# A change to a kernel

A Trainium2 kernel in Tile. Each change is traced through the code before it is run; then its result is given, and at the end why.

## The inputs

From the reference program:

~~~python
D_MODEL = 1024
BATCH = 1
SEQ = 128
DEPTH = 2
DEC_BATCH = 1
DEC_SEQ = 1024
PAST_LEN = 128
GRID_W = 64
POS_BASE = 10000.0
D_MIX = D_MODEL
W_GROUP = D_MIX // 4
N_DIR = 2
M_HEADS = 4
M_HD = W_GROUP // M_HEADS
M_CHUNK = 64
POOL_WINDOWS = (2, 4, 8, 16)
POOL_GC = W_GROUP // len(POOL_WINDOWS)
G_HEADS = 4
G_HD = W_GROUP // G_HEADS
G_CHUNK = 128
S_HEADS = 4
S_HD = W_GROUP // S_HEADS
S_GROUPS = 2
S_STATE = 128
S_CONV = 3
S_CHUNK = 64
D_FF = 2816
FFN_CONV = 3
ALPHA = (2 * DEPTH) ** 0.25
BETA = (8 * DEPTH) ** -0.25
LN_EPS = 1e-5
M_COLS = 4 * W_GROUP + 2 * N_DIR * M_HEADS
P_COLS = W_GROUP
G_COLS = 2 * W_GROUP
S_XBC = W_GROUP + 2 * S_GROUPS * S_STATE
S_COLS = W_GROUP + S_XBC + N_DIR * S_HEADS
D_IN = M_COLS + P_COLS + G_COLS + S_COLS
kernel_name = 'hybrid_mlstm_pool_gmlp_ssd_diffusion_step'
~~~

The reference program's inputs, by name, type and shape:

~~~text
x_prompt: float32 [1, 128, 1024]
x_sample: float32 [1, 1024, 1024]
state_mlstm_c: float32 [1, 2, 2, 4, 64, 64]
state_mlstm_n: float32 [1, 2, 2, 4, 64]
state_mlstm_m: float32 [1, 2, 2, 4]
state_ssd: float32 [1, 2, 2, 4, 64, 128]
c: float32 [1, 1024]
c_ctx: float32 [1024]
w_ada: float32 [2, 1024, 6144]
b_ada: float32 [2, 6144]
w_in: float32 [2, 1024, 2840]
b_igate: float32 [2, 2, 4]
b_fgate: float32 [2, 2, 4]
mlstm_norm_g: float32 [2, 256]
w_pool: float32 [2, 4, 64, 64]
pool_scale: float32 [2, 256]
w_spatial: float32 [2, 4, 128, 128]
b_spatial: float32 [2, 4, 128]
ssd_conv_w: float32 [2, 3, 768]
ssd_conv_b: float32 [2, 768]
ssd_dt_bias: float32 [2, 2, 4]
ssd_a_log: float32 [2, 2, 4]
ssd_d: float32 [2, 4]
ssd_norm_g: float32 [2, 256]
w_out: float32 [2, 1024, 1024]
ln1_g: float32 [2, 1024]
ln1_b: float32 [2, 1024]
ffn_w_up: float32 [2, 1024, 5632]
ffn_conv_w: float32 [2, 3, 5632]
ffn_conv_b: float32 [2, 5632]
ffn_w_down: float32 [2, 2816, 1024]
ln2_g: float32 [2, 1024]
ln2_b: float32 [2, 1024]
~~~

## The kernel

This version passes the check below. Parts that the changes do not touch are left out, as marked.

~~~python
import math
from contextlib import ExitStack
from itertools import chain
import concourse.bass as bass
import concourse.tile as tile
from concourse import mybir
from concourse._compat import with_exitstack
from concourse.masks import make_identity
F32 = mybir.dt.float32
F32R = mybir.dt.float32r
AF = mybir.ActivationFunctionType
ALU = mybir.AluOpType
ADD, SUB, MUL, MAX, MIN, POW = ALU.add, ALU.subtract, ALU.mult, ALU.max, ALU.min, ALU.pow
PS = bass.MemoryType.PSUM
P = 128
D = 1024
NL = 2
KD = D // P
NT = 9
CTX = 8
NCOL = 1160
NTOK = 1152
BLK = 386
HB = 290
HT = 2 * HB
AN = 1154
FF = 2816
NF = FF // P
EPS = 1e-5
WB = 4
ALPHA = (2 * NL) ** 0.25
NEG = -1e30
def hcol(i):
    return 2 + P * i if i < CTX else 1028
TOKP = (
# ... lines 36 to 39 left out
CONVP = (
# ... lines 41 to 45 left out
def kernel_body(ctx: ExitStack, tc: tile.TileContext, a, dump=None, layers=NL):
    nc = tc.nc
    V, S, G, T, Q = nc.vector, nc.scalar, nc.gpsimd, nc.tensor, nc.sync
    cp = ctx.enter_context(tc.tile_pool(name="const", bufs=1))
    hp = ctx.enter_context(tc.tile_pool(name="ht", bufs=1))
    wp = ctx.enter_context(tc.tile_pool(name="w", bufs=1))
    pp = ctx.enter_context(tc.tile_pool(name="psum", bufs=1, space=PS))
    def ps():
        return pp.tile([P, 512], F32, tag="ps", name="ps", bufs=5)
    def pf():
        return pp.tile([P, 512], F32, tag="pf", name="pf", bufs=3)
    def pool(name, side=None):
        return tc.tile_pool(name=name, bufs=1, side=side, reuse_waits="tile")
# ... lines 59 to 69 left out
    ident = cp.tile([P, P], F32, name="ident")
    make_identity(nc, ident)
    masks = cp.tile([P, 2, P], F32, name="masks")
# ... lines 73 to 77 left out
    pfac = cp.tile([P, 2, 7], F32, name="pfac")
# ... lines 79 to 82 left out
    half = cp.tile([P, 4], F32, name="half")
    V.memset(half, -0.5)
    HH = hp.tile([P, KD, NCOL], F32R, name="HH")
    HL = hp.tile([P, KD, NCOL], F32R, name="HL")
    PADS = ((0, 2), (1026, 1028), (1156, 1160))
    def zero_pads():
        for h in (HH, HL):
            for c0, c1 in PADS:
                G.memset(h[:, :, c0:c1].bitcast(F32), 0.0)
    zero_pads()
    condw = cp.tile([P, 2 * KD + 30], F32, name="condw")
# ... lines 94 to 97 left out
    pairs = cp.tile([P, 2], F32, name="pairs")
    V.tensor_reduce(pairs, ident.rearrange("p (q r) -> p r q", r=32)[:, 0:2, :], mybir.AxisListType.X, ADD)
    small = {}
    for l in range(layers):
        sp = cp.tile([P, 250], F32, name=f"pc{l}")
# ... lines 103 to 107 left out
    MF = [cp.tile([P, 2, 4, KD], F32, name=f"mf{l}") for l in range(layers)]
    def wprep(src, n=D, pl=None, eng=G, bufs=None):
        bufs = bufs or (KD - WB if pl else WB)
        hi = (pl or wp).tile([P, D], F32R, tag="wh", name="wh", bufs=bufs)
        lo = (pl or wp).tile([P, D], F32R, tag="wl", name="wl", bufs=bufs)
        raw = wp.tile([P, D], F32, tag="wr", name="wr", bufs=2)[:, :n]
        Q.dma_start(out=raw, in_=src)
        S.activation(hi[:, :n], raw, AF.Copy)
        eng.tensor_tensor(lo[:, :n], raw, hi.bitcast(F32)[:, :n], SUB)
        return hi, lo
    def mm(out, l, r, start, stop):
        T.matmul(out, l, r, start=start, stop=stop)
    def fm(out, w, c0, n, hold=None):
        wh, wl = w
        for k in range(KD):
            xh, xl = HH[:, k, c0:c0 + n], HL[:, k, c0:c0 + n]
            whk, wlk = wh[:, k * P:(k + 1) * P], wl[:, k * P:(k + 1) * P]
            b = T.matmul(out, whk, xh, start=k == 0, stop=False)
            if k == 0 and hold:
                hold(b)
            mm(out, whk, xl, False, False)
            mm(out, wlk, xh, False, k == KD - 1)
    def tm(out, i, slots, n, hold=None):
        c0 = hcol(i)
        for (wh, wl), k0, kn in slots:
            for q in range(kn):
                k = k0 + q
                xh, xl = HH[:, k, c0:c0 + P], HL[:, k, c0:c0 + P]
                b = T.matmul(out, xh, wh[:, q * n:(q + 1) * n], start=k == 0, stop=False)
                if k == 0 and hold:
                    hold(b)
                mm(out, xh, wl[:, q * n:(q + 1) * n], False, False)
                mm(out, xl, wh[:, q * n:(q + 1) * n], False, k == KD - 1)
    def bada(l, s):
        return small[l][:, 202 + 8 * s:202 + 8 * s + 8]
    SECT = {0: 0, 1: 1, 3: 2, 4: 3}
# ... lines 144 to 179 left out
    def rstd(out, var, scale=1.0):
        V.tensor_scalar(out, var, scale, EPS, MUL, ADD)
        G.tensor_tensor(out, out, half[:, 0:out.shape[-1]], POW)
    def stats(z, pl, bufs=2):
        st = pl.tile([P, 2, 6], F32, tag="st", name="st", bufs=2)
        for h in range(2):
            V.bn_stats(st[:, h, :], z[:, h * 512:(h + 1) * 512])
        mv = pl.tile([P, 2], F32, tag="mv", name="mv", bufs=max(bufs, 3))
        V.bn_aggr(mv, st.rearrange("p a b -> p (a b)"))
        rs = pl.tile([P, 1], F32, tag="rs", name="rs", bufs=bufs)
        rstd(rs, mv[:, 1:2])
        nm = pl.tile([P, 1], F32, tag="nm", name="nm", bufs=bufs)
        V.tensor_scalar(nm, mv[:, 0:1], rs, -1.0, MUL, MUL)
        return rs, nm, mv[:, 0:1]
    def stats_s(z, pl):
        junk = pl.tile([P, D], F32, tag="junk", name="junk")
        sums = pl.tile([P, 2], F32, tag="mv", name="sums", bufs=3)
        S.activation(junk, z, AF.Copy, accum_out=sums[:, 0:1])
        V.tensor_scalar(sums[:, 0:1], sums[:, 0:1], -1.0 / D, None, MUL)
        S.activation(junk, z, AF.Square, bias=sums[:, 0:1], accum_out=sums[:, 1:2])
        rs = pl.tile([P, 1], F32, tag="rs", name="rs", bufs=2)
        rstd(rs, sums[:, 1:2], 1.0 / D)
        nm = pl.tile([P, 1], F32, tag="nm", name="nm", bufs=2)
        V.tensor_tensor(nm, sums[:, 0:1], rs, MUL)
        return rs, nm, sums[:, 0:1]
    def norm(out, z, rn):
        S.activation(out, z, AF.Identity, bias=rn[1], scale=rn[0])
    def to_ht(l, which, i, xh, pl, psf=None, both=False, dve=False, spill=None, hold=lambda b: b):
        c = 0 if i < CTX else 1
        sh, sc = MF[l][:, c, 2 * which, :], MF[l][:, c, 2 * which + 1, :]
        c0 = hcol(i)
        for h in range(2):
            ks = slice(4 * h, 4 * h + 4)
            hf = pl.tile([P, 4, P], F32, tag="hf", name="hf", bufs=4 if both else 2)
            p = (psf or ps)()
            for j in range(4):
                hold(T.transpose(p[:, j * P:(j + 1) * P], xh[:, (4 * h + j) * P:(4 * h + j + 1) * P], ident))
            for j in range(4):
                k = 4 * h + j
                pj = p[:, j * P:(j + 1) * P]
                if both:
                    S.activation(HH[:, k, c0:c0 + P], pj, AF.Identity, bias=sh[:, k:k + 1], scale=sc[:, k:k + 1])
                    V.tensor_scalar(hf[:, j, :], pj, sc[:, k:k + 1], sh[:, k:k + 1], MUL, ADD)
                elif dve and h:
                    V.tensor_scalar(hf[:, j, :], pj, sc[:, k:k + 1], sh[:, k:k + 1], MUL, ADD)
                else:
                    S.activation(hf[:, j, :], pj, AF.Identity, bias=sh[:, k:k + 1], scale=sc[:, k:k + 1])
            if not both:
                S.activation(HH[:, ks, c0:c0 + P], hf, AF.Copy)
            if spill is not None:
                S.dma_start(out=spill[:, ks, c0:c0 + P], in_=hf)
            G.tensor_tensor(HL[:, ks, c0:c0 + P], hf, HH.bitcast(F32)[:, ks, c0:c0 + P], SUB)
    def load_ta(l):
        return [(wprep(a["wta"][l, :, k0 * 280:(k0 + kn) * 280], kn * 280), k0, kn) for k0, kn in ((0, 3), (3, 3), (6, 2))]
    def view(t, shape):
        n = 1
        for s in shape[1:]:
            n *= s
        v = t[:, 0:n]
        ax = "abcd"[0:len(shape) - 1]
        if len(ax) > 1:
            v = v.rearrange(f"p ({' '.join(ax)}) -> p {' '.join(ax)}", **dict(zip(ax[1:], shape[2:])))
        return v
    def halves(t):
        return [t[:, 0:512], t[:, 512:D]]
    def open_layer(l):
        es = ExitStack()
        pl = es.enter_context(pool("gates", side="right"))
        rp = pl.tile([P, 548], F32, name="rp")
        Q.dma_start(out=rp, in_=a["prow"][l].partition_broadcast(P))
        bigs = lambda n: lambda shape, name: view(pl.tile([P, 2368], F32, tag=f"big{n}", name=name), shape)
        VX = bigs(0)([P, NT, 4, 65], "vx")
        V.memset(VX[:, :, :, 64:65], 1.0)
        GT = pl.tile([P, NT, 24], F32, name="gt")
        return es, rp, bigs, VX, GT
    def ta_tile(i, ta, rp, VX, GT, psf):
        p = psf()
        tm(p[:, 0:280], i, ta, 280)
        S.activation(VX[:, i, :, 0:64], p[:, 0:256].rearrange("p (h e) -> p h e", e=64), AF.Copy)
        V.tensor_tensor(GT[:, i, :], p[:, 256:280], rp[:, 0:24], ADD)
    lays, wqs = {0: open_layer(0)}, {}
    lay = lays[0]
    with ExitStack() as es:
        lp = es.enter_context(pool("entry"))
        posc = lp.tile([P, 512], F32, name="posc")
        for h in range(2):
            Q.dma_start(out=posc[h * 64:(h + 1) * 64, :], in_=a["posc"])
        def scratch(tag, n, dt=F32):
            return lp.tile([P, D], dt, tag=tag, name=tag, bufs=n)
# ... lines 269 to 276 left out
        def enter(i):
            x = scratch("x", 8)
            pin(Q.dma_start(out=x, in_=a["x_sample"][i * P:(i + 1) * P, :] if i < CTX else a["x_prompt"]))
            if i < CTX:
                p = pf()
                for h in range(2):
                    T.matmul(p, sel[:, i * P:(i + 1) * P], posr[:, h * 512:(h + 1) * 512], start=h == 0, stop=h == 1)
                V.tensor_tensor(x[:, 512:D], x[:, 512:D], posc, ADD)
                V.tensor_tensor(x[:, 0:512], x[:, 0:512], p, ADD)
            xs.append((x, stats(x, lp, bufs=NT)))
# ... lines 287 to 318 left out
    def layer(l):
# ... lines 320 to 324 left out
        def big(slot, shape, name):
            if slot == 0 or slot == 1 and l > 0:
                return bigs(slot)(shape, name)
            return view(mp.tile([P, 2368], F32, tag=f"big{slot}", name=name), shape)
# ... lines 329 to 332 left out
        def ada_tile(q):
            if q % 2:
                return mp.tile([P, 1, 512], F32, tag="wa", name="wa", bufs=2)[:, 0]
            return mp.tile([P, 512], F32, tag="th", name="wa", bufs=2)
        ada = ada_pe(l, (2, 3, 4), ada_tile, lambda: ada_tile(1))
        def tick(n):
            for _ in range(n):
                next(ada, None)
        y = GT[:, :, 8:24]
        DT = mp.tile([P, NT, 16], F32, name="dt")
        GC = mp.tile([P, NT, 4, 2, 8], F32, name="gc")
# ... lines 344 to 360 left out
        XX = gx[:, 0:5].rearrange("p a b -> p (a b)").rearrange("p (a i c) -> p a i c", a=2, c=40)
# ... lines 362 to 373 left out
        LFR, IGR, BR, MR, RR, RM = R1[:, 0, :], R1[:, 1, :], R2[:, 0, :], R2[:, 1, :], R3[:, 0, :], R3[:, 1, :]
# ... lines 375 to 386 left out
        MIN_ = mp.tile([40, NT], F32, tag="min", name="min_")
# ... lines 388 to 406 left out
        RL = mp.tile([40, NT], F32, tag="rl", name="rl")
# ... lines 408 to 413 left out
        MO = mp.tile([40, 2], F32, tag="mo", name="mo")
# ... lines 415 to 421 left out
        WCR = mp.tile([40, NT], F32, tag="wcr", name="wcr")
# ... lines 423 to 426 left out
        WCM = mp.tile([P, 2, 2, NT], F32, name="wcm")
        WCS = mp.tile([P, 2, 4, NT], F32, name="wcs")
# ... lines 429 to 443 left out
        if dump is not None:
            dump("gc", GC.rearrange("p a b c d -> p (a b c d)"))
            dump("dt", DT.rearrange("p a b -> p (a b)"))
        def fm_block(w, j, pieces, dst, scale=1.0):
            p = pf()
            fm(p[:, 0:BLK], w, BLK * j, BLK)
            for c0, c1, t0 in pieces:
                S.activation(dst[:, t0:t0 + c1 - c0], p[:, c0:c1], AF.Copy, scale=scale)
            tick(1)
        QT, KT = big(1, [P, 2, NTOK], "qt"), big(2, [P, 2, NTOK], "kt")
# ... lines 454 to 461 left out
        def tok(i):
            return slice(i * P, (i + 1) * P)
        def bc(ap, shape):
            return ap.to_broadcast(shape)
        def decay(i, ty, d):
            e = mp.tile([P, 4, P], F32, tag="e", name="e", bufs=3)
            Q.dma_start(out=e, in_=rb_d[l][i, ty, d].partition_broadcast(P))
            G.tensor_tensor(e, e, masks[:, d].unsqueeze(1).to_broadcast([P, 4, P]), ADD)
            for h in range(4):
                S.activation(e[:, h, :], e[:, h, :], AF.Exp, bias=GC[:, i, 0, d, 4 * ty + h:4 * ty + h + 1])
            return e
        def mlstm_a(MS):
            Q.dma_start(out=MS[:, 0, :, 0, :], in_=a["sm_c"][l, :, :, 0, :])
            Q.dma_start(out=MS[:, 7, :, 1, :], in_=a["sm_c"][l, :, :, 1, :])
            for i in range(NT):
# ... lines 477 to 479 left out
                kt = mp.tile([P, 256], F32, tag="kt", name="kt", bufs=3)
                S.activation(kt, p[:, 0:256], AF.Copy)
                vw = mp.tile([P, 2, 4, 65], F32, tag="t2", name="vw", bufs=2)
# ... lines 483 to 490 left out
                if i == CTX:
                    co = mp.tile([P, 260], F32, tag="hn", name="co")
# ... lines 493 to 508 left out
        def mlstm_b(MS, i):
# ... lines 510 to 514 left out
            ns = mp.tile([P, 2, 4, 65], F32, tag="t2", name="ns", bufs=2)
# ... lines 516 to 541 left out
            rd = mp.tile([P, 2, 4], F32, tag="rd", name="rd", bufs=2)
# ... lines 543 to 545 left out
            hn = mp.tile([P, 2, 4, 64], F32, tag="hn", name="hn")
            G.tensor_tensor(hn, ns[:, :, :, 0:64], rd.unsqueeze(3).to_broadcast([P, 2, 4, 64]), MUL)
            hs = mp.tile([P, 256], F32, tag="hs", name="hs", bufs=2)
            V.tensor_tensor(hs, hn[:, 0].rearrange("p a b -> p (a b)"), hn[:, 1].rearrange("p a b -> p (a b)"), ADD)
            st = mp.tile([P, 4, 6], F32, tag="hst", name="hst", bufs=2)
            mv = mp.tile([P, 4, 2], F32, tag="hmv", name="hmv", bufs=2)
# ... lines 552 to 555 left out
            rs = mp.tile([P, 4], F32, tag="hrs", name="hrs", bufs=2)
# ... lines 557 to 578 left out
        def pooling():
            PL = big(4, [P, 2, 1176], "pl")
# ... lines 581 to 592 left out
            PB = big(5, [P, 2, N0], "pb")
# ... lines 594 to 616 left out
        def pool_mix():
            wpl = mp.tile([P, 2, P], F32, tag="wpl", name="wpl")
            Q.dma_start(out=wpl, in_=a["w_pool"][l])
            (PL, PB), = pooled
            for m in range(2):
                for s0, n, t0 in ((8, 512, 0), (520, 512, 512), (1040, P, 1024)):
                    p = pf()
                    T.matmul(p[:, 0:n], wpl[:, m, :], PL[:, m, s0:s0 + n], start=True, stop=True)
                    S.activation(PB[:, m, t0:t0 + n], p[:, 0:n], AF.Copy, scale=sp[:, 24 + m:25 + m])
                Q.dma_start(out=pl_d[l][:, m, :], in_=PB[:, m, 0:NTOK])
            yield
        def gmlp_u():
            for m in range(2):
                w = wprep(a["wfm"][l, 12 + m])
                for j, pieces in TOKP:
                    p = pf()
                    fm(p[:, 0:BLK], w, BLK * j, BLK)
                    g = mp.tile([P, BLK], F32, tag="t2", name="gu", bufs=2)
                    S.activation(g, p[:, 0:BLK], AF.Copy)
                    for c0, c1, t0 in pieces:
                        Q.dma_start(out=gu_d[l][:, m, t0:t0 + c1 - c0], in_=g[:, c0:c1])
                    yield
        def gmlp_v():
            wsp = mp.tile([P, 4, P], F32, name="wsp")
            Q.dma_start(out=wsp, in_=a["w_sp"][l])
            bsp = mp.tile([P, 2, P], F32, tag="wpl", name="bsp")
# ... lines 643 to 647 left out
            for i in range(NT + 1):
                if i < NT:
                    p = pf()
                    tm(p[:, 0:256], i, tg, 256)
                    st = mp.tile([P, 6], F32, tag="gst", name="gst", bufs=2)
                    mv = mp.tile([P, 2], F32, tag="gmv", name="gmv", bufs=2)
                    rs = mp.tile([P, 1], F32, tag="grs", name="grs", bufs=2)
# ... lines 655 to 657 left out
                    vn = mp.tile([P, 256], F32, tag="hs", name="vn", bufs=2)
                    V.tensor_scalar(vn, p[:, 0:256], mv[:, 0:1], rs, SUB, MUL)
                if prev is not None:
                    gu = mp.tile([P, 2, P], F32, tag="kt", name="gut", bufs=3)
# ... lines 662 to 667 left out
                    b = mp.tile([P, 2, P], F32, tag="kt", name="gb", bufs=3)
# ... lines 669 to 674 left out
        def run(g, n=1):
            for _ in range(n):
                next(g, None)
        def conv_bx():
            BT, XS = big(5, [P, 2, NTOK], "bt"), big(4, [P, 2, NTOK], "xs")
            ssd_in.extend((BT, XS))
            for m in range(2):
                yield from fm_conv(6 + m, 2 + m, BT[:, m, :])
            for m in range(2):
                yield from fm_conv(4 + m, m, XS[:, m, :])
# ... lines 685 to 687 left out
        MS = big(3, [P, 8, 2, 2, 65], "ms")
# ... lines 689 to 701 left out
        BT, XS = ssd_in
        CT = big(2, [P, 2, NTOK], "ct")
        WSD = mp.tile([P, NT, 2, 4], F32, name="wsd")
        DTS = DT[:, :, 8:16].rearrange("p i (d h) -> p i d h", d=2)
        V.tensor_tensor(WSD, GC[:, :, 2, :, 4:8], DTS, MUL)
        XT = big(3, [P, NT, 256], "xt")
        SS = [big(0, [P, 8, 256], "sf"), big(1, [P, 8, 256], "sb")]
        for d in range(2):
            Q.dma_start(out=SS[d][:, 7 * d, :], in_=a["s_ssd"][l, d])
        def ssd_s(i, bt, xw):
# ... lines 712 to 716 left out
            if i == CTX:
                so = mp.tile([P, 512], F32, tag="hn", name="so")
# ... lines 719 to 721 left out
            if i < 7:
                S.activation(SS[0][:, i + 1, :].rearrange("p (g x) -> p g x", g=2), uv[:, :, 0, :], AF.Copy)
            if i > 0:
                S.activation(SS[1][:, i - 1, :].rearrange("p (g x) -> p g x", g=2), uv[:, :, 1, :], AF.Copy)
        def ssd_a():
            prev = None
            for i in range(NT + 1):
                if i < NT:
                    p = ps()
                    for m in range(2):
                        T.transpose(p[:, m * P:(m + 1) * P], BT[:, m, tok(i)], ident)
                        T.transpose(p[:, (2 + m) * P:(3 + m) * P], XS[:, m, tok(i)], ident)
                    bt = mp.tile([P, 256], F32, tag="kt", name="btk", bufs=3)
                    S.activation(bt, p[:, 0:256], AF.Copy)
                    S.activation(XT[:, i, :], p[:, 256:512], AF.Copy)
                    xw = mp.tile([P, 2, 4, 64], F32, tag="t2", name="xw", bufs=2)
                    G.tensor_tensor(xw, XT[:, i, :].rearrange("p (h e) -> p h e", h=4).unsqueeze(1).to_broadcast([P, 2, 4, 64]),
                                    WSD[:, i].unsqueeze(3).to_broadcast([P, 2, 4, 64]), MUL)
                if prev is not None:
                    ssd_s(i - 1, *prev)
                prev = bt, xw
                yield
            for i in range(7):
                for d, cur, nxt in ((0, i, i + 1), (1, 7 - i, 6 - i)):
                    t = mp.tile([P, 4, 64], F32, tag="hs", name="sst", bufs=2)
                    V.tensor_tensor(t, SS[d][:, cur, :].rearrange("p (h e) -> p h e", h=4),
                                    WCS[:, d, :, cur].unsqueeze(2).to_broadcast([P, 4, 64]), MUL)
                    V.tensor_tensor(SS[d][:, nxt, :], SS[d][:, nxt, :], t.rearrange("p h e -> p (h e)"), ADD)
        def pair(i):
            return YP[:, i % 4]
        def ssd_e(i):
            e, e1 = [decay(i, 1, d) for d in range(2)]
            for d, x in enumerate((e, e1)):
                G.tensor_tensor(x, x, DTS[:, i, d].unsqueeze(2).to_broadcast([P, 4, P]), MUL)
            V.tensor_tensor(e, e, e1, ADD)
            g = ps()
            for q in range(2):
                T.matmul(g[:, q * P:(q + 1) * P], BT[:, q, tok(i)], CT[:, q, tok(i)], start=True, stop=True)
            ev = e.rearrange("p (g h) t -> p g h t", g=2)
            V.tensor_tensor(ev,
                            g[:, 0:256].rearrange("p (g t) -> p g t", g=2).unsqueeze(2).to_broadcast([P, 2, 2, P]),
                            ev, MUL)
            return e
        def ssd_y(i, e):
            py = ps()
            for h in range(4):
                T.matmul(py[:, h * 64:(h + 1) * 64], e[:, h, :], XT[:, i, h * 64:(h + 1) * 64], start=True, stop=True)
            xd = pair(i)[:, 1].rearrange("p (h e) -> p h e", h=4)
            V.tensor_tensor(xd, XT[:, i, :].rearrange("p (h e) -> p h e", h=4),
                            dsk.unsqueeze(2).to_broadcast([P, 4, 64]), MUL)
            xf = pair(i)[:, 1]
            V.tensor_tensor(xf, xf, py[:, 0:256], ADD)
            if i < CTX:
                pi = ps()
                for d in range(2):
                    for q in range(2):
                        T.matmul(pi[:, d * 256 + q * P:d * 256 + (q + 1) * P], CT[:, q, tok(i)],
                                 SS[d][:, i, q * P:(q + 1) * P], start=True, stop=True)
                yi = mp.tile([P, 2, 4, 64], F32, tag="hn", name="yi")
                V.tensor_tensor(yi, pi.rearrange("p (d h e) -> p d h e", d=2, h=4),
                                GC[:, i, 1, :, 4:8].unsqueeze(3).to_broadcast([P, 2, 4, 64]), MUL)
                V.tensor_tensor(xd, xd, yi[:, 0], ADD)
                V.tensor_tensor(xd, xd, yi[:, 1], ADD)
        def load_gates():
            return [(wprep(a["wto"][l, :, s * D:(s + 1) * D]), 2 * s, 2) for s in range(4)]
        def gate_mm(i, to):
            p = pf()
            tm(p, i, to, 512, pin)
            return p
        def gate_a(i, p):
            ym = pair(i)[:, 0]
            th = (mp.tile([P, 1, 512], F32, tag="wa", name="th", bufs=2)[:, 0] if i % 2 else
                  mp.tile([P, 512], F32, tag="th", name="th", bufs=2))
            pg = [mp.tile([P, 2, P], F32, tag="kt", name="pg", bufs=3) for _ in range(2)]
            Q.dma_start(out=ym, in_=ym_d[l][i])
            Q.dma_start(out=pg[0], in_=pl_d[l][:, :, tok(i)])
            Q.dma_start(out=pg[1], in_=gu_d[l][:, :, tok(i)])
            S.activation(th, p, AF.Tanh, scale=0.5)
            V.scalar_tensor_tensor(ym, th[:, 0:256], 1.0, ym, ADD, MUL)
            zz = th[:, 256:512]
            V.scalar_tensor_tensor(zz, zz, 1.0, p[:, 256:512], ADD, MUL)
            return zz, pg
        def gate_b(i, zz, pg):
            c0 = hcol(i)
            ym, ysr = pair(i)[:, 0], pair(i)[:, 1]
            V.tensor_tensor(ysr, ysr, zz, MUL)
            ssq = mp.tile([P, 2], F32, tag="ssq", name="ssq", bufs=2)
            for g in range(2):
                V.scalar_tensor_tensor(zz[:, 0:P], ysr[:, g * P:(g + 1) * P], 1.0, ysr[:, g * P:(g + 1) * P],
                                       MUL, MUL, accum_out=ssq[:, g:g + 1])
            rs = mp.tile([P, 2], F32, tag="srs", name="srs", bufs=2)
            rstd(rs, ssq, 1.0 / 512)
            for g in range(2):
                V.scalar_tensor_tensor(ysr[:, g * P:(g + 1) * P], ysr[:, g * P:(g + 1) * P], rs[:, g:g + 1],
                                       ng_s[:, g * P:(g + 1) * P], MUL, MUL)
            q = ps()
            for j in range(4):
                src = ym if j < 2 else ysr
                T.transpose(q[:, j * P:(j + 1) * P], src[:, (j % 2) * P:(j % 2 + 1) * P], ident)
            qv = q.rearrange("p (k t) -> p k t", k=4)
            S.activation(HH[:, 0:4, c0:c0 + P], qv, AF.Copy)
            V.tensor_tensor(HL[:, 0:4, c0:c0 + P], qv, HH.bitcast(F32)[:, 0:4, c0:c0 + P], SUB)
            for j in range(2):
                k = 4 + 2 * j
                S.activation(HH[:, k:k + 2, c0:c0 + P], pg[j], AF.Copy)
                (G if j else V).tensor_tensor(HL[:, k:k + 2, c0:c0 + P], pg[j], HH.bitcast(F32)[:, k:k + 2, c0:c0 + P], SUB)
        sa = ssd_a()
        cf = chain(fm_conv(8, 4, CT[:, 0, :], pin), fm_conv(9, 5, CT[:, 1, :], pin))
        for i in range(NT + 1):
            run(sa)
            if i % 3 < 2:
                run(cf)
            if i == 8:
                to = load_gates()
                p0 = gate_mm(0, to)
                e = {0: ssd_e(0)}
            tick(2)
        run(sa)
        tick(99)
        YP = big(4, [P, 4, 2, 256], "yp")
        ga = {}
        for i in range(NT + 1):
            if i + 1 < NT:
                e[i + 1] = ssd_e(i + 1)
            if i < NT:
                ga[i] = gate_a(i, gate_mm(i, to) if i else p0)
                ssd_y(i, e.pop(i))
            if i > 0:
                gate_b(i - 1, *ga.pop(i - 1))
        es.close()
        fs = ExitStack()
        op = fs.enter_context(pool("out"))
        ws = ExitStack()
        opw = ws.enter_context(pool("outw", side="right"))
        gb = {}
        def row(pl, tag, src, bufs=1):
            t = pl.tile([P, D], F32, tag=tag, name=tag, bufs=bufs)
            Q.dma_start(out=t, in_=src.partition_broadcast(P))
            return t
        wo = [wprep(a["wout"][l, k * P:(k + 1) * P, :], eng=V if k % 2 == 0 else G) for k in range(WB)]
        g1l = row(op, "g1", gate_d[l][0, 0], 2)
        g1c = row(op, "g1", gate_d[l][0, 1], 2)
        lng = row(op, "lng", a["lnp"][l, 0])
        lnb = row(op, "lnb", a["lnp"][l, 1])
        wo += [wprep(a["wout"][l, k * P:(k + 1) * P, :], pl=opw, eng=V if k % 2 == 0 else G) for k in range(WB, KD)]
        def project(i):
            c0 = hcol(i)
            p = [ps(), ps()]
            for k in range(KD):
                (wh, wl), xh, xl = wo[k], HH[:, k, c0:c0 + P], HL[:, k, c0:c0 + P]
                for x, w in ((xh, wh), (xh, wl), (xl, wh)):
                    for h in range(2):
                        mm(p[h], x, w[:, h * 512:(h + 1) * 512], k == 0 and w is wh and x is xh, k == KD - 1 and x is xl)
            return p
        def residual(i, p):
            g1 = g1l if i < CTX else g1c
            z = op.tile([P, D], F32, tag="z", name="z", bufs=3)
            x = op.tile([P, D], F32, tag="x", name="x", bufs=3)
            Q.dma_start(out=x, in_=xin[l][i * P:(i + 1) * P, :])
            for h in range(2):
                V.tensor_tensor(z[:, h * 512:(h + 1) * 512], p[h], g1[:, h * 512:(h + 1) * 512], MUL)
            V.scalar_tensor_tensor(z, x, ALPHA, z, MUL, ADD)
            return z, x, stats(z, op)
        def affine(i, z, x, rn):
            norm(x, z, rn)
            V.tensor_tensor(x, x, lng, MUL)
            (V if i >= 7 else G).tensor_tensor(x, x, lnb, ADD)
            Q.dma_start(out=xmid[l][i * P:(i + 1) * P, :], in_=x)
        NP = 2
        w0, u0 = {}, {}
        def row_tile(name="row"):
            return up_.tile([P, NCOL], F32, tag="row", name=name, bufs=6)
        def plain(f, j):
            if f not in w0:
                w0[f] = [wprep(a["wup"][l, f + NF * part], eng=G if f else V) for part in range(2)]
                u0[f] = row_tile("ug"), row_tile("uv")
            for part in range(2):
                p = pf()
                fm(p[:, 0:HB], w0[f][part], HB * j, HB)
                S.activation(u0[f][part][:, HB * j:HB * (j + 1)], p[:, 0:HB], AF.Copy)
        pq, st1 = {}, {}
        for i in range(NT + 2):
            if i < NT:
                pq[i] = project(i)
            if i == CTX:
                ws.close()
                us = ExitStack()
                up_ = us.enter_context(pool("up", side="right"))
            if 1 <= i <= NT:
                st1[i - 1] = residual(i - 1, pq[i - 1])
            if i == NT:
                plain(0, 0)
            if i >= 2:
                z, x, _ = st1[i - 2]
                rn2 = stats(x, op)
            if 1 <= i <= NT:
                affine(i - 1, *st1[i - 1])
            if i > NT:
                plain(0, 1)
                plain(0, 2)
                plain(1, 0)
            if i >= 2:
                norm(z, x, rn2)
                to_ht(l, 1, i - 2, z, op, pf if i < NT else ps, spill=hs_d[l],
                      **({"hold": pin} if i >= NT else {}))
        fs.close()
        ts = ExitStack()
        tpl = ts.enter_context(pool("tcomb"))
        def hi_lo(hi, lo, src, eng=V):
            S.activation(hi, src, AF.Copy)
            eng.tensor_tensor(lo, src, hi.bitcast(F32), SUB)
        def tbuf(n, dt=F32R):
            return tpl.tile([P, 2, HB], dt, tag=f"t{n}", name="tc", bufs=1)
        def sum_tile():
            return up_.tile([P, D], F32, tag="sw", name="sw")
        TC = {}
        def combos(b, r):
            t1, t2 = slice(HB * b, HB * (b + 1)), slice(HT + HB * b, HT + HB * (b + 1))
            for kp in range(2):
                n = 2 * b + kp
                ka, kb = slice(2 * kp, 2 * kp + 2), slice(4 + 2 * kp, 6 + 2 * kp)
                x2, x3, x4 = [tbuf(m, F32) for m in ((18, 19, 20), (21, 22, 23), (18, 19, 20), (22, 23))[n]] +                     ([view(sum_tile(), [P, 2, HB])] if n == 3 else [])
                x1 = r[:, ka]
                for dst, ks, t in ((x1, ka, t1), (x3, ka, t2), (x2, kb, t2), (x4, kb, t1)):
                    Q.dma_start(out=dst, in_=hs_d[l][:, ks, t])
                pin(V.tensor_tensor(x1, x3, x1, SUB))
                V.tensor_tensor(x3, x2, x3, SUB)
                V.tensor_tensor(x2, x2, x1, SUB)
                V.tensor_tensor(x4, x2, x4, SUB)
                for j, x, eng in ((0, x2, V), (1, x3, G), (2, x4, V)):
                    hi, lo = tbuf(6 * n + 2 * j), tbuf(6 * n + 2 * j + 1)
                    hi_lo(hi, lo, x, eng)
                    TC[j, b, kp] = hi, lo
        def cw(f, part):
            m = f + NF * part
            return sp[:, 26 + 4 * m:30 + 4 * m]
        def conv(f, ug, uv):
            t = []
            for part, u in ((0, ug), (1, uv)):
                c = cw(f, part)
                t.append(row_tile("cv"))
                o = t[part][:, 1:NCOL - 1]
                S.activation(o, u[:, 1:NCOL - 1], AF.Identity, scale=c[:, 1:2], bias=c[:, 3:4])
                yield
                V.scalar_tensor_tensor(o, u[:, 0:NCOL - 2], c[:, 0:1], o, MUL, ADD)
                V.scalar_tensor_tensor(o, u[:, 2:NCOL], c[:, 2:3], o, MUL, ADD)
                if part == 0:
                    S.activation(o, o, AF.Silu)
                yield
            g, v = (x[:, 2:2 + AN] for x in t)
            V.tensor_tensor(v, v, g, MUL)
            Q.dma_start(out=act_d[l][f], in_=v)
        def pieces(f, out):
            rg, rv = (wp.tile([P, D], F32, tag="wr", name="wr", bufs=2) for _ in range(2))
            Q.dma_start(out=rg, in_=a["wup"][l, f])
            Q.dma_start(out=rv, in_=a["wup"][l, f + NF])
            h0, h1 = slice(0, 512), slice(512, D)
            slots = []
            def put(src):
                n = len(out)
                if n % 2 == 0:
                    slots.append([wp.tile([P, D], F32R, tag=t, name=t, bufs=WB) for t in ("wh", "wl")])
                hi, lo = (x[:, h0 if n % 2 == 0 else h1] for x in slots[-1])
                hi_lo(hi, lo, src)
                out.append((hi, lo))
            yield
            s1, s4 = halves(sum_tile())
            G.tensor_tensor(s1, rv[:, h0], rv[:, h1], ADD)
            G.tensor_tensor(rv[:, h0], rg[:, h0], rv[:, h0], SUB)
            yield
            put(rg[:, h0])
            G.tensor_tensor(rg[:, h0], s1, rg[:, h0], SUB)
            yield
            put(rg[:, h0])
            G.tensor_tensor(s4, rg[:, h1], rg[:, h0], SUB)
            yield
            put(rg[:, h1])
            put(rv[:, h0])
            yield
            put(s1)
            yield
            put(rv[:, h1])
            put(s4)
        def product(out, w, xh, xl, first):
            wh, wl = w
            for k in range(4):
                ks = slice(k * P, (k + 1) * P)
                for n, (x, y) in enumerate(((wh, xh), (wh, xl), (wl, xh))):
                    T.matmul(out, x[:, ks], y[k], start=first and k + n == 0, stop=k == 3 and n == 2,
                             skip_group_check=not first)
        def seven(f, w, ug, uv):
            A, B, C, E = {}, {}, {}, {}
            s1, s2 = {}, {}
            cols = lambda k0, c0: [[[x[:, k0 + k, c:c + HB] for k in range(4)] for x in (HH, HL)] for c in (c0, c0 + HB)]
            x11, x21, x22, xt1 = cols(0, 0), cols(4, 0), cols(4, HT), cols(0, HT)
            t2, t3, t4 = ([[[TC[j, b, k // 2][h][:, k % 2] for k in range(4)] for h in range(2)] for b in range(2)]
                          for j in range(3))
            steps = ((A, x11, True), (B, t2, True), (A, x21, False), (B, t3, False), (C, xt1, True), (E, t4, True), (C, x22, False))
            for n, (bank, x, first) in enumerate(steps):
                for b in range(2):
                    if first:
                        bank[b] = (pf if bank is C else ps)()[:, 0:HB]
                    product(bank[b], w[n], *x[b], first)
                for b in range(2):
                    o1, o2 = slice(HB * b, HB * (b + 1)), slice(HT + HB * b, HT + HB * (b + 1))
                    q = bank[b]
                    if n == 0:
                        s1[b] = up_.tile([P, HB], F32, tag="s1", name="s1", bufs=2)
                        S.activation(s1[b], q, AF.Copy)
                    elif n == 1:
                        s2[b] = up_.tile([P, HB], F32, tag="s2", name="s2", bufs=2)
                        V.tensor_tensor(s2[b], q, s1[b], ADD)
                    elif n == 2:
                        S.activation(ug[:, o1], q, AF.Copy)
                    elif n == 3:
                        V.tensor_tensor(s1[b], q, s1[b], ADD)
                    elif n == 4:
                        V.tensor_tensor(uv[:, o2], q, s1[b], ADD)
                    elif n == 5:
                        V.tensor_tensor(uv[:, o1], s1[b], q, SUB)
                    else:
                        V.tensor_tensor(ug[:, o2], q, s2[b], ADD)
                yield
        nxt = []
        prep = pieces(NP, nxt)
        next(prep)
        plain(1, 1)
        plain(1, 2)
        t1s = [row_tile("hr").rearrange("p (k c) -> p k c", k=4) for b in range(2)]
        for b in range(2):
            combos(b, t1s[b])
        plain(0, 3)
        plain(1, 3)
        next(prep)
        for b in range(2):
            t2 = slice(HT + HB * b, HT + HB * (b + 1))
            hi_lo(HH[:, 0:4, t2], HL[:, 0:4, t2], t1s[b])
        for _ in range(2):
            next(prep, None)
        for _ in conv(0, *u0[0]):
            pass
        for _ in prep:
            pass
        cv = conv(1, *u0[1])
        groups = [[0, 1, 2], [3, 4, 5], [6, 7, 8, 9]] + [[10 + 3 * n, 11 + 3 * n, 12 + 3 * n] for n in range(4)]
        loaded = {}
        def act_split(f, r):
            hi, lo = (x[:, f % 8, :] for x in (HH, HL))
            hi_lo(hi[:, 2:2 + AN], lo[:, 2:2 + AN], r, G if f % 2 else V)
            return hi, lo
        def wdn(f, pl=None):
            return wprep(a["wdn"][l, f * P:(f + 1) * P, :], pl=pl, eng=G if f % 2 else V, bufs=3 if pl else WB)
        def ahead():
            def load(f):
                rows.append(row_tile("ar")[:, 0:AN])
                Q.dma_start(out=rows[-1], in_=act_d[l][f])
            rows, ws = [], []
            loaded[0] = [], ws
            load(0)
            yield
            load(1)
            yield
            ws.append(wdn(0))
            yield
            yield
            ws.append(wdn(1))
            loaded[0][0].append(act_split(0, rows[0]))
            yield
            loaded[0][0].append(act_split(1, rows[1]))
            load(2)
            yield
            ws.append(wdn(2))
            loaded[0][0].append(act_split(2, rows[2]))
        for f in range(NP, NF):
            ug, uv = row_tile("ug"), row_tile("uv")
            w, nxt = nxt, []
            prep = pieces(f + 1, nxt) if f + 1 < NF else ahead()
            for _ in seven(f, w, ug, uv):
                next(cv, None)
                next(prep, None)
            for _ in chain(cv, prep):
                pass
            cv = conv(f, ug, uv)
        for _ in cv:
            pass
        ts.close()
        us.close()
        es = ExitStack()
        aes = ExitStack()
        ap = aes.enter_context(pool("act", side="right"))
        cpool = es.enter_context(pool("accp"))
        ACC = cpool.tile([P, NT, D], F32, name="acc")
        tes = ExitStack()
        w2 = tes.enter_context(pool("w2"))
        rp = tes.enter_context(pool("ada"))
        def act_load(f):
            r = ap.tile([P, AN], F32, tag="row", name="ar", bufs=3)
            Q.dma_start(out=r, in_=act_d[l][f])
            return act_split(f, r)
        def down(fs_, acts, ws, i, mode):
            c0 = hcol(i)
            p = [ps(), ps()]
            n = len(fs_)
            for q in range(n):
                (ah, al), (wh, wl) = acts[q], ws[q]
                xh, xl = ah[:, c0:c0 + P], al[:, c0:c0 + P]
                for h in range(2):
                    mm(p[h], xh, wh[:, h * 512:(h + 1) * 512], q == 0, False)
                for h in range(2):
                    mm(p[h], xh, wl[:, h * 512:(h + 1) * 512], False, False)
                for h in range(2):
                    mm(p[h], xl, wh[:, h * 512:(h + 1) * 512], False, q == n - 1)
            for h in range(2):
                o = ACC[:, i, h * 512:(h + 1) * 512]
                if mode == "first":
                    S.activation(o, p[h], AF.Copy)
                elif mode == "add":
                    V.tensor_tensor(o, o, p[h], ADD)
            return p
        def wide():
            return rp.tile([P, D], F32, tag="wa", name="wa", bufs=3)
        twin = []
        def ada_tile(q):
            if q % 2 == 0:
                twin[:] = halves(wide())
            return twin[q % 2]
        ada = ada_pe(l, (5,), ada_tile, lambda: ada_tile(0))
        if l + 1 < layers:
            ada = chain(ada, ada_pe(l + 1, (0, 1), ada_tile, lambda: ada_tile(0)))
        def stage(gi):
            if gi < len(groups):
                pl = w2 if gi % 2 else None
                loaded[gi] = [act_load(f) for f in groups[gi]], [wdn(f, pl) for f in groups[gi]]
        for gi, fl in enumerate(groups):
            stage(gi + 1)
            at, ws = loaded.pop(gi)
            if gi < len(groups) - 2:
                for i in range(NT):
                    down(fl, at, ws, i, "first" if gi == 0 else "add")
                    if gi > 0:
                        next(ada, None)
                        next(ada, None)
                continue
            if gi == len(groups) - 2:
                for _ in ada:
                    pass
                g2 = None
                for i in range(NT):
                    down(fl, at, ws, i, "add")
                    if i in (0, CTX):
                        g2 = rp.tile([P, D], F32, tag="g2", name="g2")
                        Q.dma_start(out=g2, in_=gate_d[l][1, 0 if i < CTX else 1].partition_broadcast(P))
                    x = wide()
                    Q.dma_start(out=x, in_=xmid[l][i * P:(i + 1) * P, :])
                    G.tensor_tensor(ACC[:, i, :], ACC[:, i, :], g2, MUL)
                    V.scalar_tensor_tensor(ACC[:, i, :], x, ALPHA, ACC[:, i, :], MUL, ADD)
                continue
            tes.close()
            tes = ExitStack()
            tp = tes.enter_context(pool("ln2"))
            g2l = row(tp, "g2", gate_d[l][1, 0], 2)
            g2c = row(tp, "g2", gate_d[l][1, 1], 2)
            lng = row(tp, "lng", a["lnp"][l, 2])
            lnb = row(tp, "lnb", a["lnp"][l, 3])
            more = l + 1 < layers
            pq, rq = {}, {}
            for i in range(NT + 3):
                if i < NT:
                    pq[i] = down(fl, at, ws, i, None)
                if i == CTX:
                    aes.close()
                    zero_pads()
                    if more:
                        lay = lays[l + 1] = open_layer(l + 1)
                        ta = load_ta(l + 1)
                        wqs[l + 1] = [wprep(a["wfm"][l + 1, m]) for m in range(2)]
                if 1 <= i <= NT:
                    g2 = g2l if i < NT else g2c
                    o = ACC[:, i - 1, :]
                    for h in range(2):
                        hs = slice(h * 512, (h + 1) * 512)
                        z = tp.tile([P, 512], F32, tag="zr", name="zr", bufs=2)
                        V.tensor_tensor(z, pq[i - 1][h], g2[:, hs], MUL)
                        V.tensor_tensor(o[:, hs], o[:, hs], z, ADD)
                    rq[i - 1] = stats_s(o, tp) if i < CTX else stats(o, tp)
                if 2 <= i < NT + 2 and more:
                    rn2 = stats(ACC[:, i - 2, :], tp)
                if 1 <= i <= NT:
                    if more or i >= CTX:
                        rs, _, mean = rq[i - 1]
                        V.scalar_tensor_tensor(o, o, mean, lng, ADD if i < CTX else SUB, MUL)
                        V.scalar_tensor_tensor(o, o, rs, lnb, MUL, ADD)
                    else:
                        norm(o, o, rq[i - 1])
                        V.tensor_tensor(o, o, lng, MUL)
                        V.tensor_tensor(o, o, lnb, ADD)
                    r = slice((i - 1) * P, i * P)
                    Q.dma_start(out=xin[l + 1][r, :] if more else (a["y_lat"][r, :] if i <= CTX else a["y_ctx"]), in_=o)
                if 2 <= i < NT + 2 and more:
                    z = ACC[:, i - 2, :]
                    norm(z, z, rn2)
                    to_ht(l + 1, 0, i - 2, z, tp, pf, dve=i - 2 >= 5)
                if more and i >= NT:
                    for n in range(i - 2) if i == NT else (i - 3,):
                        ta_tile(n, ta, lay[1], lay[3], lay[4], ps)
        tes.close()
        es.close()
    for l in range(layers):
        layer(l)
def _layouts(x):
    import numpy as np
    L = NL
    f = lambda n: np.asarray(x[n])
    w_in = f("w_in")
    kp = lambda w: w.reshape(L, KD, P, w.shape[-1]).transpose(0, 2, 1, 3)
    fmt = lambda w: w.reshape(L, KD, P, -1, P).transpose(0, 3, 2, 1, 4).reshape(L, -1, P, D)
    sl = lambda s, n: w_in[:, :, s:s + n]
    r = {}
    r["wfm"] = fmt(np.concatenate([sl(0, 512), sl(2064, 768), sl(1040, 512)], -1))
    r["wta"] = kp(np.concatenate([sl(512, 256), sl(1024, 16), sl(2832, 8)], -1)).reshape(L, P, KD * 280)
    r["wto"] = kp(np.concatenate([sl(768, 256), sl(1808, 256)], -1)).reshape(L, P, KD * 512)
    r["wtg"] = kp(sl(1552, 256)).reshape(L, P, KD * 256)
    wo = f("w_out")
    wo = np.concatenate([wo[:, 0:256], wo[:, 768:1024], wo[:, 256:768]], 1)
    r["wout"] = wo
    r["wup"] = fmt(f("ffn_w_up"))
    r["wdn"] = f("ffn_w_down")
# ... lines 1249 to 1272 left out
    def enc(n):
        ang = np.arange(n, dtype=np.float32)[:, None] * fr[None, :]
        return np.concatenate([np.sin(ang), np.cos(ang)], -1).astype(np.float32)
# ... lines 1276 to 1278 left out
_OUTS = {
# ... lines 1280 to 1285 left out
def kernel(**inputs):
# ... lines 1287 to 1291 left out
    for name, v in _layouts(inputs).items():
        arrays[f"in_{name}"] = v
        args[name] = nc.dram_tensor(f"in_{name}", v.shape, mybir.dt.from_np(v.dtype), kind="ExternalInput").ap()
    for name, shape in _OUTS.items():
        args[name] = nc.dram_tensor(f"out_{name}", shape, F32, kind="ExternalOutput").ap()
# ... lines 1297 to 1300 left out
    L = NL
# ... lines 1302 to 1312 left out
~~~

## The check

Each version is built for the chip and then run in the instruction-level simulator with its race detector on. The run must end, and the outputs must be finite and agree with the reference within bounds. A version can fail by a data race, a semaphore race, a deadlock, NaN or inf, wrong values, a read of memory that it has not written, or a refusal by the build. The simulator fills memory that was never written with NaN and refuses most reads of bytes that still belong to an earlier tile. Tile gives a tile its slot at its first write; tiles of one tag take their slots in the order in which the code first writes them, while other ready work may be reordered; a deadlock over slots is found when the kernel is built. The race detector takes semaphore waits and drains, with what follows from them, as order. Queue order serves between TensorE's matmuls and transposes, except in the row-tile case below; on another engine it does not order a compute instruction's write after an earlier compute instruction's read, whatever the distance. It also counts as data races, when nothing orders them, two engines on one PSUM bank and 32-partition quadrant, reads included; two matmuls from different row tiles of one tiling mode into one bank and quadrant; and two Pool instructions in which different Q7 cores both read or both write the same 16 partitions, the cores being counted from each operand's start partition. A wait on an engine's compute instruction covers its earlier compute instructions. Most reads of SBUF or PSUM bytes last written under another tensor's name are refused, padding included.

## Change 1, to the kernel above

~~~diff
--- before.py
+++ after.py
@@ -919,7 +919,6 @@
             if i > NT:
                 plain(0, 1)
                 plain(0, 2)
-                plain(1, 0)
             if i >= 2:
                 norm(z, x, rn2)
                 to_ht(l, 1, i - 2, z, op, pf if i < NT else ps, spill=hs_d[l],
@@ -931,7 +930,7 @@
             S.activation(hi, src, AF.Copy)
             eng.tensor_tensor(lo, src, hi.bitcast(F32), SUB)
         def tbuf(n, dt=F32R):
-            return tpl.tile([P, 2, HB], dt, tag=f"t{n}", name="tc", bufs=1)
+            return (up_ if n < 4 else tpl).tile([P, 2, HB], dt, tag=f"t{n}", name="tc", bufs=1)
         def sum_tile():
             return up_.tile([P, D], F32, tag="sw", name="sw")
         TC = {}
@@ -1045,6 +1044,7 @@
         nxt = []
         prep = pieces(NP, nxt)
         next(prep)
+        plain(1, 0)
         plain(1, 1)
         plain(1, 2)
         t1s = [row_tile("hr").rearrange("p (k c) -> p k c", k=4) for b in range(2)]
~~~

### Trace

1. The diff, in order.
 - Hunk 1 drops `plain(1, 0)` from the `i > NT` branch. It touches tag `wr` (2 bufs), `wh`/`wl` (4 bufs), `row` and `pf`.
 - Hunk 2 sends `tbuf(n)` for n < 4 to `up_`: tags t0..t3, 2·290·4 = 2320 bytes each.
 - Hunk 3 puts `plain(1, 0)` after `prep = pieces(NP, nxt)` and its first `next(prep)`.

2. Does the `up` pool still fit? It opens at i == CTX beside `op`, then lives beside `tpl`. Before padding, growth is 4·2320 = 9280 bytes, and `tpl` loses the same: from 24·2320 = 55680 to 46400. So `tpl` + `up` is unchanged. The `op` pool holds g1 8192, lng and lnb 8192, z 12288, x 12288 and hf 4096, which is 45056, plus a few hundred bytes of statistics. With 9280 added that is about 54.6 KB, below the 55680 that the passing version put beside the old `up`. The space closes.

3. Are the t0..t3 tiles written before they are read, and do they live long enough? `combos` writes `hi, lo = tbuf(6 * n + 2 * j), tbuf(6 * n + 2 * j + 1)`. For n = 0, j = 0 and 1 these are t0..t3, written by `hi_lo`. The raw tiles use numbers 18 to 23, still in `tpl` as F32. `seven` reads `TC` before both `ts.close()` and `us.close()`. Dtypes and shapes do not change. This closes.

4. Is `w0[1]` still made before use? `plain` fills it under `if f not in w0`. The removed call ran only at i = 10, the last trip of range(11). The new call precedes `plain(1, 1)`, and `conv(1, *u0[1])` comes later. Blocks 0 to 3 of `u0[1]` are all written. The order of names is sound.

5. Which tiles hold `wr` at the new place? The first `next(prep)` runs `rg, rv = (wp.tile([P, D], F32, tag="wr", name="wr", bufs=2) for _ in range(2))` and the two `Q.dma_start` loads, then stops at `yield`. Both slots are now given: one to rg, one to rv. Their reads lie in later steps: `G.tensor_tensor(s1, rv[:, h0], rv[:, h1], ADD)`, `put(rg[:, h0])`, and so on to `put(rv[:, h1])` in the last step. `plain(1, 0)` then calls `wprep` twice, each with `raw = wp.tile([P, D], F32, tag="wr", name="wr", bufs=2)[:, :n]` and `Q.dma_start(out=raw, in_=src)`. These are the third and fourth `wr` tiles, needing rg or rv released.

6. Can rg or rv be released while raw waits, since ready work may be reordered? rg needs its last read, `put(rg[:, h1])`; rv needs `put(rv[:, h1])`. Each `put` writes `hi` in a `wh` tile taken with `bufs=WB`, by `S.activation(hi, src, AF.Copy)`. In code order those `wh` tiles come after the two that `wprep` makes for `w0[1]`. Tiles of one tag are first written in code order, so the first `put` follows `S.activation(hi[:, :n], raw, AF.Copy)`. That needs raw filled, and raw needs rg's slot. The chain is raw → release of rg → `put` → `wh` of `w0[1]` → raw.

7. Would free `wh` slots break the ring? Of four, `w0[0]` holds two. Seven pieces need `slots` at n = 0, 2, 4, 6, that is four tiles. Even with the order in `wh` set aside, `put(rg[:, h1])` is the third piece and opens the second tile, so rg might go, but rv is read at the sixth piece, in the third tile, and the `w0[0]` slots must go first. Their last reader is `plain(0, 3)`, whose `pf` tile follows those of `plain(1, 0)`, `plain(1, 1)` and `plain(1, 2)`. Those matmuls need both parts of `w0[1]`, the second raw taking rv's slot. The ring shuts again.

8. Was it open before? With the call at i = 10, both raws were loaded, read by their `S.activation` and `tensor_tensor`, and free before rg and rv were loaded. The pieces' `wh` tiles then waited only for matmuls of `plain`, which needed no further `wr`. The move alone creates the cycle.

9. Remaining places: `row` takes u0[0], u0[1] and two `hr` tiles, four of six. The `pf` tiles of the moved call are each read by one ScalarE copy. Neither adds a fault.

10. Weighing: the space and the moved t tags hold. The `wr` cycle depends on no timing and is met while slots are assigned, before any value exists. The forecast is a deadlock over slots, found by the build.

Verdict before the run: it deadlocks (chance of passing: 3 in 100).

### Result

The version deadlocked.

~~~text
DeadlockException: Deadlock detected!
Tile wr_6151 (needed by I-6152, InstDMACopy from kernel.py::114) is waiting for a slot of tag 'wr' (without tag= or offset=, a tile's tag is its name) of pool 'w' (bufs=2); all of that tag's slots are held by wr_6145, wr_6146.
Tile sw_6517 (needed by I-6518, InstTensorTensor from kernel.py::988) is waiting for a slot of tag 'sw' (without tag= or offset=, a tile's tag is its name) of pool 'up' (bufs=1); all of that tag's slots are held by sw_6392.
Tile tc_6368 (needed by I-6371, InstDMACopy from kernel.py::945) is waiting for a slot of tag 't19' of pool 'tcomb' (bufs=1); all of that tag's slots are held by tc_6322.
Tile tc_6367 (needed by I-6372, InstDMACopy from kernel.py::945) is waiting for a slot of tag 't18' of pool 'tcomb' (bufs=1); all of that tag's slots are held by tc_6321.
Tile tc_6369 (needed by I-6373, InstDMACopy from kernel.py::945) is waiting for a slot of tag 't20' of pool 'tcomb' (bufs=1); all of that tag's slots are held by tc_6323.
Tile tc_6391 (needed by I-6394, InstDMACopy from kernel.py::945) is waiting for a slot of tag 't23' of pool 'tcomb' (bufs=1); all of that tag's slots are held by tc_6346.
Tile tc_6390 (needed by I-6395, InstDMACopy from kernel.py::945) is waiting for a slot of tag 't22' of pool 'tcomb' (bufs=1); all of that tag's slots are held by tc_6345.
If the tiles on a line above must be live at the same time, raise bufs= for their tag or give some of them another tag.
  line 1297, in kernel: with tile.TileContext(nc, schedule_with_timeline_sim=True) as tc:
~~~

## Trying a fix

Steps 5 and 6 already found this. The `wr` line names wr_6151, a raw of the moved `plain(1, 0)`; wr_6145 and wr_6146 are rg and rv of `pieces`. The raws must be written before the first `next(prep)`, with the call still below the loop.

~~~diff
--- before.py
+++ after.py
@@ -1044,6 +1044,6 @@
         nxt = []
         prep = pieces(NP, nxt)
+        plain(1, 0)
         next(prep)
-        plain(1, 0)
         plain(1, 1)
         plain(1, 2)
~~~

Creating the generator writes nothing, so both raws of `w0[1]` now take `wr` before rg and rv and leave by their ScalarE copy and subtraction. The `wh` and `wl` tags hold two tiles each for `w0[0]` and `w0[1]`, four of four, and the order of first writes is that of the passing kernel. The waits on `sw` and t18 to t23 should go with it. Remaining risk: 9280 bytes more in `up` beside `op`, and ordering by the unprinted `pin`; both look small. Chance of passing: 88 in 100.

The patched version passed the check.

The pass shows that the build no longer stops; by the code order of first writes, the two raws of `w0[1]` take `wr` before `rg` and `rv`. The patched version was not run on a chip. "The waits on `sw` and t18 to t23 should go with it" is wrong in two ways. The message names no t21, and the tiles still wait for the earlier tiles on their slots; those waits can now be met. The patch cures the fault and restores the order in which the passing kernel first writes these `wr` tiles. It keeps the `up` tags and the call below the loop, and gives up only the call's place after the weight loads. "must be written before" is too strong: a third `wr` slot would also open the ring, if space allows.

## Why change 1 failed

The deciding rule, that tiles of one tag are first written in code order and a slot is taken at that write, comes from the check's description. The kernel before the change was protected by its call in the `i > NT` branch, ahead of `pieces`.

The message also shows a block before any `put`: the `sw` tile of `pieces` waits, likely for the `sum_tile` of `combos`. Likely `combos` is stuck because its `hr` tiles share tag `row` with `u0[1]`, whose first write is in the moved `plain(1, 0)` and needs `raw`.

On a chip. The build stops while the instructions are being ordered, so no program exists and nothing reaches a chip.

The trace in hindsight. The forecast was right. Step 5 decided it by counting four `wr` tiles on two slots; step 6 closed a ring through `wh`. The message shows an earlier stop on `sw`, which the trace did not follow.

Step 9 is false: "four of six". `u0[0]`, `u0[1]` and two `hr` tiles are 2 + 2 + 2 = six of six, and "Neither adds a fault" misses that `hr` follows the `u0[1]` rows, likely the second ring.

Step 3 is false in "The raw tiles use numbers 18 to 23": at n = 3 the last is `sum_tile()` in `up_`, and `x1` is a `row` tile.

Step 7's "the second raw taking rv's slot" does not follow: one `wr` slot can serve both raws in turn, since each raw is free after its two readers. In that step's own case, with the order in `wh` set aside and rg gone, what blocks is `wh`: `w0[0]` and the first two tiles of `pieces` hold all four slots, so the first raw's readers have nowhere to write. Step 6's ring does not rest on it.

The patched version keeps the moved `t0` to `t3` tags, which bears out step 2's "The space closes". It also keeps the call below the loop, so what makes the cycle is the call's place after the first `next(prep)`.

To carry over. When a call that takes tiles is moved past the first step of a generator, count the tiles of each shared tag that the suspended generator already holds. Then check whether its remaining steps need a tile whose first write comes behind the moved call, or a slot that is freed only by work behind it.
